# A change to a kernel

A Trainium2 kernel in raw Bass. Each change is traced through the code before it is run; then its result is given, and at the end why.

## The inputs

From the reference program:

~~~python
D_MODEL = 1024
BATCH = 1
SEQ = 256
DEPTH = 2
N_META = 16
NORM_EPS = 1e-6
RWKV_HEADS = 8
RWKV_HEAD_DIM = 64
RWKV_WIDTH = RWKV_HEADS * RWKV_HEAD_DIM
LORA_W = 64
LORA_A = 64
LORA_G = 128
RWKV_IN = 3 * RWKV_WIDTH + LORA_W + LORA_A + LORA_G
GN_EPS = 64e-5
LRU_BLOCKS = 8
LRU_BLOCK = 64
LRU_WIDTH = LRU_BLOCKS * LRU_BLOCK
CONV_WIDTH = 4
LRU_C = 8.0
EVEN_IN = RWKV_IN + 2 * LRU_WIDTH
EVEN_MIX = RWKV_WIDTH + LRU_WIDTH
GLA_HEADS = 4
GLA_DK = 128
GLA_DV = 256
GLA_KEY_WIDTH = GLA_HEADS * GLA_DK
GLA_VAL_WIDTH = GLA_HEADS * GLA_DV
GLA_LORA = 16
GLA_TAU = 16.0
GLA_CHUNK = 64
ODD_IN = 2 * GLA_KEY_WIDTH + 2 * GLA_VAL_WIDTH + GLA_LORA
N_GROUPS = 4
EXPERTS_PER_GROUP = 8
N_EXPERTS = N_GROUPS * EXPERTS_PER_GROUP
TOP_K = 2
EXPERT_FF = 256
N_EVEN = (DEPTH + 1) // 2
N_ODD = DEPTH // 2
kernel_name = 'hybrid_rwkv7_rglru_gla_hmoe'
~~~

The reference program's inputs, by name, type and shape:

~~~text
x: float32 [1, 256, 1024]
meta: float32 [16, 1024]
e_norm: float32 [1, 1024]
e_w_in: float32 [1, 1024, 2816]
e_mu: float32 [1, 1792]
e_decay0: float32 [1, 512]
e_decay_up: float32 [1, 64, 512]
e_iclr0: float32 [1, 512]
e_iclr_up: float32 [1, 64, 512]
e_gate_up: float32 [1, 128, 512]
e_k_k: float32 [1, 512]
e_k_a: float32 [1, 512]
e_r_k: float32 [1, 512]
e_ln_g: float32 [1, 512]
e_ln_b: float32 [1, 512]
e_conv_w: float32 [1, 4, 512]
e_conv_b: float32 [1, 512]
e_lru_wa: float32 [1, 8, 64, 64]
e_lru_ba: float32 [1, 512]
e_lru_wx: float32 [1, 8, 64, 64]
e_lru_bx: float32 [1, 512]
e_lru_lambda: float32 [1, 512]
e_w_out: float32 [1, 1024, 1024]
o_norm: float32 [1, 1024]
o_w_in: float32 [1, 1024, 3088]
o_g_up: float32 [1, 16, 512]
o_g_b: float32 [1, 512]
o_head_gain: float32 [1, 1024]
o_w_out: float32 [1, 1024, 1024]
m_norm: float32 [2, 1024]
m_w_group: float32 [2, 1024, 4]
m_b_group: float32 [2, 4]
m_w_router: float32 [2, 1024, 32]
m_b_router: float32 [2, 32]
m_w_gate: float32 [2, 32, 1024, 256]
m_w_up: float32 [2, 32, 1024, 256]
m_w_down: float32 [2, 32, 256, 1024]
final_norm: float32 [1024]
~~~

## The kernel

This version passes the check below. Parts that the changes do not touch are left out, as marked.

~~~python
from contextlib import ExitStack
import concourse.bass as bass
from concourse import mybir
ALU = mybir.AluOpType
ACT = mybir.ActivationFunctionType
AXX = mybir.AxisListType.X
F32 = mybir.dt.float32
BF16 = mybir.dt.bfloat16
I32 = mybir.dt.int32
U32 = mybir.dt.uint32
P = 128
D = 1024
KD = D // P
META = 16
SEQ = 256
T = META + SEQ
L = 64
NC = 5
TP = NC * L
PAD = TP - T
EPS = 1e-6
GN_EPS = 64e-5
E_IN = 2816
O_IN = 3088
NE = 32
NG = 4
FF = 256
NPAIR = NE // 2
NIT = NPAIR // 2
SLOTS = 64
SLAB = 4 * TP
FAR = 4096.0
TILES = [(META, P), (META + P, P), (0, META)]
PV = {}
# ... lines 35 to 40 left out
NPV = _at
O_GROUPS = [(2048, 16), (0, 256), (256, 256), (512, 256), (768, 256)] + [(1024 + 256 * i, 256) for i in range(4)] \
    + [(2064 + 256 * i, 256) for i in range(4)]
E_TILES = [14, 15, 16, 17, 18, 19, 20, 21, 12, 13, 4, 5, 6, 7, 0, 1, 2, 3, 8, 9, 10, 11]
def program(nc, a, out, y_dram, upto=9):
    ctx = ExitStack()
    with ctx:
        def sb(name, shape, dt=F32):
            return ctx.enter_context(nc.sbuf_tensor(name, shape, dt))
        def sem(name):
            return ctx.enter_context(nc.semaphore(name))
        ps = ctx.enter_context(nc.psum_tensor("ps", [P, 8, 512], F32))
        RA = sb("RA", [P, 12288])
        W = sb("W", [P, 21 * SLAB])
        U = sb("U", [P, 8192])
# ... lines 56 to 59 left out
        id64 = sb("id64", [P, 64])
        before = sb("before", [P, P])
        m_ar = sb("m_ar", [P, 2, L])
        m_lev = sb("m_lev", [P, 6, L])
        reset = sb("reset", [P, SLAB], BF16)
        pv = sb("pv", [P, NPV])
        gains = sb("gains", [P, 4, KD])
        slam = sb("slam", [P, 8, 4])
        omka = sb("omka", [P, 4])
        epsb = sb("epsb", [P, 2])
        dlast = sb("dlast", [P, 4, NC])
        wr = sb("wr", [P, KD, NG + NE])
        np_i = sb("np_i", [P, 2], I32)
        iota_b = sb("iota_b", [P, SLOTS], BF16)
        rev = sb("rev", [P, 8])
        lims = sb("lims", [P, 5])
        tok_i = sb("tok_i", [P, 3], I32)
        tok_l = sb("tok_l", [P, 3], I32)
        tokp = sb("tokp", [P, 2, 3])
        def arr(first, *dims):
            n = 1
            for d in dims:
                n *= d
            v = W[:, first * SLAB:first * SLAB + n]
            names = " ".join("abcdef"[:len(dims)])
            return v.rearrange(f"p ({names}) -> p {names}", **{"abcdef"[i]: d for i, d in enumerate(dims)}) \
                if len(dims) > 1 else v
        block = ctx.enter_context(nc.Block())
        S = {}
        def s(name):
            if name not in S:
                S[name] = sem(name)
            return S[name]
        xtok = U[:, 0:3 * D].rearrange("p (t d) -> p t d", t=3)
        xnE = arr(19, KD, T)
        rT, kT, vT, aT, LW, CUM, EX, KK, KM = (arr(i, 4, TP) for i in range(9))
        AR = arr(9, 4, NC, 2, L)
        Kt, Bt, BV, GT = (arr(i, 4, TP) for i in (11, 12, 13, 14))
        mixT = arr(15, 8, T)
        MA = arr(19, NC, 4, 2, L)
        MB = arr(17, NC, 4, 2, L)
        CT = arr(1, NC, 4, L)
        X, XT, YY = (arr(i, NC, 4, L) for i in (3, 4, 5))
        Vtk, Ktk, Btk = (arr(i, NC, 4, L) for i in (6, 7, 8))
        RH = W[:, 2 * SLAB:2 * SLAB + 256].rearrange("p (j v) -> p j v", j=4)
        nSA = W[:, 2 * SLAB + 256:2 * SLAB + 512].rearrange("p (j v) -> p j v", j=4)
        oT = arr(11, 4, TP)
        ST = W[:, 12 * SLAB:12 * SLAB + 256].rearrange("p (j v) -> p j v", j=4)
        STn = W[:, 12 * SLAB + 256:12 * SLAB + 512].rearrange("p (j v) -> p j v", j=4)
        raw = W[:, 4 * SLAB:4 * SLAB + 4 * 273].rearrange("p (s t) -> p s t", s=4)
        WA, GD, DT = (W[:, 5 * SLAB + i * T:5 * SLAB + (i + 1) * T] for i in range(3))
# ... lines 111 to 125 left out
        EB = arr(18, 4, TP)
        PT = arr(14, 3, 4, L)
# ... lines 128 to 130 left out
        SG = arr(17, 4, FF)
# ... lines 132 to 135 left out
        PLACE = {1: (0, 0), 2: (0, 1), 3: (1, 0), 4: (1, 1), 0: (2, 0)}
        slot_w = [RA[:, 0:12288].rearrange("p (e w) -> p e w", e=2), W[:, 0:12288].rearrange("p (e w) -> p e w", e=2)]
        xpart = U[:, 0:3072].bitcast(BF16).rearrange("p (t x d) -> p t x d", t=2, x=3)
        xmeta = U[0:96, 3072:3584].bitcast(BF16)
# ... lines 140 to 145 left out
        sel = U[:, 6806:6814].rearrange("p (b x) -> p b x", b=2)
        ix = U[:, 6816:6818]
        inext, icur = (U[:, i:i + 2].bitcast(U32) for i in (6820, 6822))
        wnext, wcur = U[:, 6824:6826], U[:, 6826:6828]
        yst = W[:, 12288:14336].rearrange("p (s d) -> p s d", s=2)
        rest = W[:, 14336:17408].rearrange("p (u d) -> p u d", u=6)
        yrow = W[:, 12288:18432].rearrange("p (t x d) -> p t x d", t=3, x=2)
        at = [18432]
        def rt(*dims, dt=F32):
            n = 1
            for d in dims:
                n *= d
            w = n if dt != BF16 else (n + 1) // 2
            v = W[:, at[0]:at[0] + w]
            at[0] += w
            if dt != F32:
                v = v.bitcast(dt)[:, 0:n]
            names = " ".join("abcd"[:len(dims)])
            return v.rearrange(f"p ({names}) -> p {names}", **{"abcd"[i]: d for i, d in enumerate(dims)}) \
                if len(dims) > 1 else v
        rsM = rt(T)
        LG = rt(3, NG + NE)
        BI = rt(NG + NE)
        gmax, gsum, v1, v2, w1, w2 = (rt(3) for _ in range(6))
        eg, ohg, sg4 = rt(3, NG), rt(3, NG), rt(3, NG)
        pe4 = rt(3, NG, 8)
        el, oh1, oh2, s8 = (rt(3, 8) for _ in range(4))
        O1, O2, AA, WT, RM = (rt(3, NE) for _ in range(5))
        RMx = rt(NE)
        cmp5, cmx = rt(5), rt(1)
        VV = rt(3, NPAIR, 12, dt=BF16)
        fnb = arr(0, D)
        fss = rt(2)
        assert at[0] <= 19 * SLAB
        @block.sync
        def _(sp):
            sp_passes = {-1: 0}
            for n, (t0, cnt) in enumerate(TILES):
                src = a["x"][0, t0 - META:t0 - META + cnt, :] if t0 else a["meta"]
                sp.dma_start(xtok[0:cnt, n, :], src).then_inc(s("ld_x"), 16)
            w_in = a["e_w_in"][0].rearrange("(p k) c -> p k c", k=KD)
            for g in range(11):
# ... lines 188 to 193 left out
            def experts(y):
                p0 = sp_passes[y - 1]
                gate, up = (a[key][y].rearrange("e (p k) f -> p e (k f)", k=KD) for key in ("m_w_gate", "m_w_up"))
                down = a["m_w_down"][y].rearrange("e (p k) d -> p e (k d)", k=2)
                def pair(slot, i, it):
                    sp.wait_ge(s("gu_done"), 2 * it + slot + 1)
                    sp.dma_start(slot_w[slot][:, :, 0:2048], gate[:, bass.ds(i, 2), :]).then_inc(s(f"ld_gu{slot}"), 16)
                    sp.dma_start(slot_w[slot][:, :, 2048:4096], up[:, bass.ds(i, 2), :]).then_inc(s(f"ld_gu{slot}"), 16)
                    sp.wait_ge(s("rows_done"), 2 * it + slot + 1)
                    sp.dma_start(slot_w[slot][:, :, 4096:6144], down[:, bass.ds(i, 2), :]).then_inc(s(f"ld_d{slot}"), 16)
                first = p0 * NIT
                pair(0, 0, first)
                sp.wait_ge(s("res_add"), KD * (y + 1))
                pair(1, 2, first)
                with sp.Fori(1, NIT) as n:
                    for slot in range(2):
                        pair(slot, 4 * n + 2 * slot, n + first)
                sp.wait_ge(s("npass"), y + 1)
                passes = sp_passes[y] = sp.value_load(np_i[0:1, y:y + 1], min_val=1, max_val=5)
                with sp.If(passes > 1):
                    with sp.Fori(1, passes) as q:
                        with sp.Fori(0, NIT) as n:
                            for slot in range(2):
                                pair(slot, 4 * n + 2 * slot, (q + p0) * NIT + n)
# ... lines 218 to 230 left out
            sp.wait_ge(s("pe_end"), 2)
            sp.dma_start(fnb, a["final_norm"].rearrange("(o d) -> o d", o=1).broadcast_to([P, D])).then_inc(s("ld_fn"), 16)
            for n in range(2):
                sp.wait_ge(s("out_set"), n + 1)
# ... lines 235 to 237 left out
        def _(act):
            act_passes = {-1: 0}
            n_link = [0]
            def link(ins):
                n_link[0] += 1
                ins.then_inc(s("act_chain"), 1)
                act.wait_ge(s("act_chain"), n_link[0])
# ... lines 245 to 251 left out
            act.dma_start(pvr[PV["conv_w"]:PV["conv_w"] + 16, :],
                          a["e_conv_w"].rearrange("o i (r c) -> (o i r) c", c=P)).then_inc(s("ld_pv"), 16)
            for n, v in enumerate((a["e_norm"][0], a["o_norm"][0], a["m_norm"][0], a["m_norm"][1])):
                act.dma_start(gains[:, n, :], v.rearrange("(p k) -> p k", k=KD)).then_inc(s("ld_gain"), 16)
            act.dma_start(lora[0:64, :], a["e_decay_up"][0]).then_inc(s("ld_lora"), 16)
            act.dma_start(lora[64:128, :], a["e_iclr_up"][0]).then_inc(s("ld_lora"), 16)
            act.dma_start(gup, a["e_gate_up"][0]).then_inc(s("ld_lora"), 16)
            for n, key in enumerate(("e_lru_wa", "e_lru_wx")):
                for h in range(2):
                    act.dma_start(lruw[64 * h:64 * h + 64, n],
                                  a[key][0].rearrange("(j h) i o -> h i j o", h=2)[h]).then_inc(s("ld_lruw"), 16)
            act.wait_ge(s("h_ready"), 5)
            act.wait_ge(s("eps_set"), 1)
            for k in range(KD):
                nc.scalar.activation(sq[:, k], hT[:, k], ACT.Square).then_inc(s("sq0"), 1)
            act.wait_ge(s("aux_done"), 1)
            nc.scalar.activation(rs, ps[:, 4, 0:T], ACT.Sqrt, bias=epsb[:, 0:1], scale=1.0 / D).then_inc(s("aux_evac"), 1)
            act.wait_ge(s("lam_abs"), 1)
            nc.scalar.activation(slam[:, 1], slam[:, 0], ACT.Exp, scale=-1.0).then_inc(s("lam_exp"), 1)
            def evac(n):
                m = E_TILES[n]
                act.wait_ge(s("proj_done"), n + 1)
                src = ps[:, n % 4, 0:T]
                if 14 <= m < 18:
                    dst = xb[:, m - 14, 3:T + 3]
                elif m >= 18:
                    dst = gb[:, m - 18]
                else:
                    i = n - 8
                    if i == 0:
                        act.wait_ge(s("pads_zero"), 1)
                    if i >= 4:
                        act.wait_ge(s("shifted"), i - 3)
                    dst = raw[:, i % 4, 1:T + 1]
                nc.scalar.activation(dst, src, ACT.Copy).then_inc(s("proj_evac"), 1)
            def aux(u, *ins_of):
                act.wait_ge(s("aux_done"), u + 1)
                nc.scalar.activation(*ins_of[:3], **ins_of[3]).then_inc(s("aux_evac"), 1)
            for n in range(10):
                evac(n)
            for g in range(2):
                for j in range(4):
                    u = 1 + 4 * g + j
                    b = PV["ba" if g == 0 else "bx"] + j
                    aux(u, (ga, gi)[g][:, j], ps[:, 4 + u % 4, 0:T], ACT.Sigmoid, dict(bias=pv[:, b:b + 1]))
            act.wait_ge(s("shifted"), 2)
            nc.scalar.activation(WA[0:64, :], WA[0:64, :], ACT.Tanh).then_inc(s("lora_in"), 1)
            nc.scalar.activation(GD[:, :], GD[:, :], ACT.Sigmoid).then_inc(s("lora_in"), 1)
            for n in range(10, 14):
                evac(n)
            act.wait_ge(s("slam_set"), 1)
            act.wait_ge(s("aux_evac"), 9)
            for j in range(4):
                nc.scalar.activation(aa[:, j], ga[:, j], ACT.Exp, scale=slam[:, 5, j:j + 1]).then_inc(s("lru_a"), 1)
            for j in range(4):
                nc.scalar.activation(t1[:, j], ga[:, j], ACT.Tanh, scale=slam[:, 5, j:j + 1]).then_inc(s("lru_a"), 1)
            act.wait_ge(s("lru_in"), 1)
            nc.scalar.activation(t2, t2, ACT.Tanh, scale=0.7978845608028654).then_inc(s("lru_a"), 1)
            act.wait_ge(s("lru_in"), 2)
            nc.scalar.activation(t1, t1, ACT.Sqrt, scale=-1.0).then_inc(s("lru_a"), 1)
            act.wait_ge(s("pads_zero"), 1)
            for j in range(4):
                u = 9 + j
                aux(u, EX[:, j, PAD:TP], ps[:, 4 + u % 4, 0:T], ACT.Sigmoid,
                    dict(bias=pv[:, PV["decay0"] + j:PV["decay0"] + j + 1]))
            for j in range(4):
                u = 13 + j
                aux(u, aT[:, j, PAD:TP], ps[:, 4 + u % 4, 0:T], ACT.Sigmoid,
                    dict(bias=pv[:, PV["iclr0"] + j:PV["iclr0"] + j + 1]))
            for j in range(4):
                u = 17 + j
                act.wait_ge(s("aux_done"), 21)
                aux(u, GT[:, j, PAD:TP], ps[:, 4 + u % 4, 0:T], ACT.Copy, {})
            for n in range(14, 22):
                evac(n)
            for j in range(4):
                u = 21 + j
                aux(u, Kt[:, j], ps[:, 4 + u % 4, 0:TP], ACT.Sqrt, {})
            act.wait_ge(s("cum_set"), 1)
            nc.scalar.activation(EX, LW, ACT.Exp).then_inc(s("exps"), 1)
            act.wait_ge(s("ex_used"), 1)
            nc.scalar.activation(EX, CUM, ACT.Exp).then_inc(s("exps"), 1)
            act.wait_ge(s("ex_used"), 2)
            nc.scalar.activation(EX, CUM, ACT.Exp, scale=-1.0).then_inc(s("exps"), 1)
            for j in range(4):
                u = 25 + j
                aux(u, BV[:, j], ps[:, 4 + u % 4, 0:TP], ACT.Copy, {})
            for c in range(NC):
# ... lines 340 to 342 left out
                nc.scalar.activation(Btk[:, c], ps[:, 3, 256:512].rearrange("p (j v) -> p j v", j=4),
                                     ACT.Copy).then_inc(s("tok_evac"), 1)
            for n in range(5 * NC):
                act.wait_ge(s("y_done"), n + 1)
                nc.scalar.activation(YY[:, n % NC], ps[:, 4 + n % 2, 0:256].rearrange("p (j v) -> p j v", j=4),
                                     ACT.Copy).then_inc(s("y_evac"), 1)
            for c in range(NC):
                act.wait_ge(s("rh_done"), c + 1)
# ... lines 351 to 356 left out
                nc.scalar.activation(oT[:, :, c * L:(c + 1) * L], ps[:, 2, 0:256].rearrange("p (j v) -> p j v", j=4),
                                     ACT.Copy).then_inc(s("o_evac"), 1)
            for j in range(4):
                u = 29 + j
                aux(u, LW[:, j, 0:T], ps[:, 4 + u % 4, 0:T], ACT.Copy, dict(scale=1.0 / L))
            for j in range(4):
                u = 33 + j
                aux(u, CUM[:, j, 0:T], ps[:, 4 + u % 4, 0:T], ACT.Sqrt, dict(bias=epsb[:, 1:2], scale=1.0 / L))
            def norm(i, dst, scratch, after):
                act.wait_ge(s(after[0]), after[1])
                for k in range(KD):
                    nc.scalar.activation(sq[:, k], hT[:, k], ACT.Square).then_inc(s("nsq"), 1)
                act.wait_ge(s("nss"), i)
                nc.scalar.activation(scratch, ps[:, 7, 0:T], ACT.Sqrt, bias=epsb[:, 0:1], scale=1.0 / D) \
                    .then_inc(s("nrs"), 1)
            def experts(y):
                p0 = act_passes[y - 1]
                norm(2 * y + 1, xnE, rsM, ("res_add", KD * (y + 1)))
                act.dma_start(wr[:, :, 0:NG], a["m_w_group"][y].rearrange("(p k) c -> p k c", k=KD)).then_inc(s("ld_wr"), 16)
                act.dma_start(wr[:, :, NG:], a["m_w_router"][y].rearrange("(p k) c -> p k c", k=KD)).then_inc(s("ld_wr"), 16)
                act.dma_start(BI[:, 0:NG], a["m_b_group"][y:y + 1, :].broadcast_to([P, NG])).then_inc(s("ld_bi"), 16)
                act.dma_start(BI[:, NG:], a["m_b_router"][y:y + 1, :].broadcast_to([P, NE])).then_inc(s("ld_bi"), 16)
                for n, (t0, cnt) in enumerate(TILES):
                    act.wait_ge(s("row_tr"), 3 * y + n + 1)
                    if n == 2:
                        act.wait_ge(s("xm_set"), y + 1)
                    for hf in range(2):
                        src, c = ps[0:cnt, 2 * n + hf, :], slice(hf * 512, hf * 512 + 512)
                        dst = xpart[:, n, 0, c] if n < 2 else xmeta[0:META, c]
                        nc.scalar.activation(dst, src, ACT.Copy).then_inc(s("part1"), 1)
                for n in range(3):
                    for hf in range(2):
                        act.wait_ge(s("rest1"), 6 * y + 2 * n + hf + 1)
                        c = slice(hf * 512, hf * 512 + 512)
                        dst = xpart[:, n, 1, c] if n < 2 else xmeta[32:32 + META, c]
                        nc.scalar.activation(dst, rest[0:TILES[n][1], 2 * n + hf], ACT.Copy).then_inc(s("part2"), 1)
                act.wait_ge(s("route_in"), 2 * y + 1)
                nc.scalar.activation(eg, eg, ACT.Exp).then_inc(s("route_exp"), 1)
                act.wait_ge(s("route_in"), 2 * y + 2)
                nc.scalar.activation(w2, w2, ACT.Exp).then_inc(s("route_exp"), 1)
                act.wait_ge(s("npass"), y + 1)
                passes = act_passes[y] = act.value_load(np_i[0:1, y:y + 1], min_val=1, max_val=5)
                def gathered(it):
                    act.wait_ge(s("g_done"), it + 1)
                    for b in range(2):
                        ins = nc.scalar.activation(xgT[:, 2 * b:2 * b + 2], ps[:, b, :].rearrange("p (k t) -> p k t", k=2),
                                                   ACT.Copy)
                    ins.then_inc(s("xga"), 1)
                def tables(it):
                    act.wait_ge(s("tb_done"), it + 1)
                    nc.scalar.activation(tbs, ps[:, 5, 256:278].rearrange("p (b x) -> p b x", b=2), ACT.Copy) \
                        .then_inc(s("tb_evac"), 1)
                def step(it, more):
                    for b in range(2):
# ... lines 411 to 418 left out
                        nc.scalar.activation(hidT, ps[:, 5, 0:FF].rearrange("p (k t) -> p k t", k=2),
                                             ACT.Copy).then_inc(s("hte"), 1)
                        act.wait_ge(s("rows_done"), i + 3)
                        act.wait_ge(s("idx_set"), i + 1)
# ... lines 423 to 431 left out
                act.wait_ge(s("scat"), y + 1)
                for n, (t0, cnt) in enumerate(TILES):
                    for x in range(2):
                        act.dma_start(yrow[0:cnt, n, x, :], y_dram[x * T + t0:x * T + t0 + cnt, :]) \
                            .then_inc(s(f"ld_y{n}"), 16)
            act.sem_inc(s("ya"), 1)
            experts(0)
            if upto < 2:
                return
            act.dma_start(gupO[:, :], a["o_g_up"][0]).then_inc(s("ld_gupO"), 16)
            norm(2, xnO, rsO, ("h_ready", 10))
            for n in range(29):
                act.wait_ge(s("oproj"), n + 1)
                b = ps[:, n % 4]
                if n == 0:
                    args = (gdT, b[0:16, 0:T], ACT.Copy)
                elif n < 5:
                    args = (qO[:, n - 1, PAD:TP], b[:, 0:T], ACT.Copy)
                elif n < 9:
                    args = (kO[:, n - 5, PAD:TP], b[:, 0:T], ACT.Copy)
                elif n < 21:
                    g, t = (n - 9) // 3, (n - 9) % 3
# ... lines 454 to 470 left out
            act.wait_ge(s("cu_set"), 1)
            nc.scalar.activation(EB, CU, ACT.Exp).then_inc(s("ge"), 1)
            act.wait_ge(s("kd_in"), 1)
            nc.scalar.activation(EA, EA, ACT.Exp).then_inc(s("ge"), 1)
            for i in range(6):
                act.wait_ge(s("lev_in"), i + 1)
                e = (EB, EA)[i % 2]
                nc.scalar.activation(e, e, ACT.Exp).then_inc(s("lev_e"), 1)
                if i == 0:
                    act.wait_ge(s("kdt_done"), 1)
# ... lines 481 to 485 left out
            for i in range(NC):
                act.wait_ge(s("og_done"), i + 1)
                nc.scalar.activation(oG[:, :, i * L:(i + 1) * L], ps[:, i % 2, :].rearrange("p (x t) -> p x t", x=8),
                                     ACT.Copy).then_inc(s("og_evac"), 1)
            act.wait_ge(s("og_evac"), NC)
            for x in range(8):
# ... lines 492 to 503 left out
        def _(pool):
            pool_passes = {-1: 0}
            n_link = [0]
            def link(ins):
                n_link[0] += 1
                ins.then_inc(s("pool_chain"), 1)
                pool.wait_ge(s("pool_chain"), n_link[0])
            def keep(dst, src, pattern, base, mult=1, op=ALU.is_ge):
                link(pool.affine_select(out=dst, in_=src, pattern=pattern, compare_op=op, fill=0.0, base=base,
                                        channel_multiplier=mult))
# ... lines 514 to 534 left out
            for b in range(2):
                pool.sem_inc(s(f"y_free{b}"), 1)
            pool.iota(iota_b[:, :], [[1, SLOTS]], base=0, channel_multiplier=0, allow_small_or_imprecise_dtypes=True)
            for i in range(8):
                pool.memset(rev[:, i:i + 1], float(8 - i))
            for i in range(5):
                pool.memset(lims[:, i:i + 1], float(SLOTS * i))
            for n, (t0, _) in enumerate(TILES):
                link(pool.iota(tok_i[:, n:n + 1], [[1, 1]], base=t0, channel_multiplier=1))
            pool.sem_inc(s("consts"), 1)
            def experts(y):
                p0 = pool_passes[y - 1]
                pool.wait_ge(s("npass"), y + 1)
                passes = pool_passes[y] = pool.value_load(np_i[0:1, y:y + 1], min_val=1, max_val=5)
                last_out = pool.to_reg(2 * T - 1)
                with pool.Fori(0, passes) as q:
                    with pool.Fori(0, NIT) as n:
                        it = (q + p0) * NIT + n
                        for b in range(2):
                            pool.wait_ge(s("ya"), 2 * it + b + 2)
                            pool.wait_ge(s("yd"), 2 * it + b + 2)
                            pool.sem_inc(s("pool_go"), 1)
                            pool.indirect_dma_start(out=y_dram, out_offset=bass.IndirectOffsetOnAxis(ap=icur[:, b:b + 1], axis=0),
                                                    in_=yst[:, b, :], in_offset=None,
                                                    bounds_check=last_out, oob_is_err=False).then_inc(s(f"y_st{b}"), 16)
                        for b in range(2):
                            pool.wait_ge(s(f"y_st{b}"), it * 16 + 16)
                            pool.sem_inc(s(f"y_free{b}"), 1)
                pool.sem_inc(s("scat"), 1)
# ... lines 564 to 566 left out
        def _(pe):
# ... lines 568 to 587 left out
            def proj(n):
                if n >= 4:
                    pe.wait_ge(s("proj_evac"), n - 3)
                if n % 2 == 0:
                    g = n // 2
                    pe.wait_ge(s(f"ld_w{g % 6}"), 16 * (g // 6 + 1))
                for k in range(KD):
                    if n == 0:
                        pe.wait_ge(s("xn0"), k + 1)
                    ins = pe.matmul(ps[:, n % 4, 0:T], wring[:, (n // 2) % 6, k, (n % 2) * P:(n % 2) * P + P],
                                    xnE[:, k], start=(k == 0), stop=(k == KD - 1))
                ins.then_inc(s("proj_done"), 1)
            def aux(u, *pairs, n=T):
                if u >= 5:
                    pe.wait_ge(s("aux_evac"), u - 3)
                for out_rows, lhs, rhs in pairs:
                    ins = pe.matmul(ps[out_rows, 4 + u % 4, 0:n], lhs, rhs, start=True, stop=True)
                ins.then_inc(s("aux_done"), 1)
            full = slice(0, P)
            for n in range(10):
                proj(n)
            pe.wait_ge(s("aux_evac"), 1)
            pe.wait_ge(s("conv"), 1)
            pe.wait_ge(s("ld_lruw"), 64)
            for g in range(2):
                for j in range(4):
                    aux(1 + 4 * g + j, *[(slice(64 * h, 64 * h + 64), lruw[64 * h:64 * h + 64, g, j],
                                          xc[64 * h:64 * h + 64, j]) for h in range(2)])
            for n in range(10, 14):
                proj(n)
            pe.wait_ge(s("ld_lora"), 48)
            pe.wait_ge(s("lora_in"), 2)
            for g in range(2):
                r = slice(64 * g, 64 * g + 64)
                for j in range(4):
                    aux(9 + 4 * g + j, (full, lora[r, j * P:(j + 1) * P], WA[r, :]))
            for j in range(4):
                aux(17 + j, (full, gup[:, j * P:(j + 1) * P], GD[:, :]))
            for n in range(14, 22):
                proj(n)
            pe.wait_ge(s("delta_in"), 1)
            pe.wait_ge(s("consts"), 2)
            for j in range(4):
                aux(21 + j, (full, onesbd[:, :], Bt[:, j]), n=TP)
            pe.wait_ge(s("delta_in"), 2)
# ... lines 633 to 679 left out
                def heads(bank, *terms):
                    for j in range(4):
                        for i, (lhs, rhs) in enumerate(terms):
                            for h in range(2):
                                r = slice(64 * h, 64 * h + 64)
                                ins = pe.matmul(ps[r, bank, j * L:(j + 1) * L], lhs(r, j), rhs(r, j),
                                                start=(i == 0), stop=(i == len(terms) - 1))
                    return ins
# ... lines 688 to 706 left out
            def out_proj(y):
                pe.wait_ge(s("ld_wout"), 16 * (y + 1))
                pe.wait_ge(s("mix_ready"), y + 1)
                for m in range(KD):
                    if m >= 4:
                        pe.wait_ge(s("res_add"), KD * y + m - 3)
                    for k in range(8):
                        ins = pe.matmul(ps[:, m % 4, 0:T], wout[:, k, m::KD], mixT[:, k], start=(k == 0), stop=(k == 7))
                    ins.then_inc(s("res_done"), 1)
            def norm(i):
                for k in range(KD):
                    pe.wait_ge(s("nsq"), 8 * i + k - 7)
                    ins = pe.matmul(ps[:, 7, 0:T], ones[:, :], sq[:, k], start=(k == 0), stop=(k == KD - 1))
                ins.then_inc(s("nss"), 1)
            def experts(y):
                p0 = pe_passes[y - 1]
                norm(2 * y + 1)
                pe.wait_ge(s("xn"), KD * (2 * y + 1))
                pe.wait_ge(s("ld_wr"), 32 * (y + 1))
                for m in range(2):
                    for n, (t0, cnt) in enumerate(TILES):
# ... lines 728 to 739 left out
                M = META
# ... lines 741 to 749 left out
                passes = pe_passes[y] = pe.value_load(np_i[0:1, y:y + 1], min_val=1, max_val=5)
                pe.wait_ge(s("part2"), 6 * y + 6)
                pe.wait_ge(s("part3"), 6 * y + 6)
                def gather(it, n, ks):
                    for k in ks:
# ... lines 755 to 916 left out
        def _(v):
            v_passes = {-1: 0}
            n_link = [0]
            def link(ins):
                n_link[0] += 1
                ins.then_inc(s("dve_chain"), 1)
                v.wait_ge(s("dve_chain"), n_link[0])
            def col(name, j):
                return pv[:, PV[name] + j:PV[name] + j + 1]
# ... lines 926 to 985 left out
            tt(t2, t2, gb, ALU.mult).then_inc(s("lru_in"), 1)
            def shift(i, dst, m):
                v.wait_ge(s("proj_evac"), 9 + i)
                q = raw[:, i % 4]
                link(tt(DT, q[:, 0:T], q[:, 1:T + 1], ALU.subtract))
                stt(out=dst, in0=DT, scalar=col("mu", m), in1=q[:, 1:T + 1], op0=ALU.mult, op1=ALU.add) \
                    .then_inc(s("shifted"), 1)
                v.wait_ge(s("shifted"), i + 1)
            shift(0, WA, 12)
            shift(1, GD, 13)
            for j in range(4):
                shift(2 + j, kT[:, j, PAD:TP], 4 + j)
            v.wait_ge(s("lru_a"), 8)
            link(tt(xb[:, :, 0:T], aa, aa, ALU.mult))
            stt(out=t1, in0=xb[:, :, 0:T], scalar=1.0, in1=t1, op0=ALU.add, op1=ALU.mult).then_inc(s("lru_in"), 1)
            v.wait_ge(s("lru_a"), 9)
            link(stt(out=t2, in0=t2, scalar=1.0, in1=gb, op0=ALU.add, op1=ALU.mult))
            link(tt(gi, gi, xc, ALU.mult))
            v.wait_ge(s("lru_a"), 10)
            link(tt(gi, gi, t1, ALU.mult))
            for j in range(4):
                last = v.tensor_tensor_scan(hh[:, j], aa[:, j], gi[:, j], 0.0, ALU.mult, ALU.add)
            link(last)
            link(stt(out=mixT[:, 4:8], in0=hh, scalar=0.5, in1=t2, op0=ALU.mult, op1=ALU.mult))
            for j in range(4):
                shift(6 + j, rT[:, j, PAD:TP], j)
            for j in range(4):
                shift(10 + j, vT[:, j, PAD:TP], 8 + j)
            for j in range(4):
                last = v.tensor_scalar(KK[:, j], kT[:, j], col("k_k", j), None, ALU.mult)
            link(last)
            tt(Bt, KK, KK, ALU.mult).then_inc(s("delta_in"), 1)
            v.wait_ge(s("aux_evac"), 17)
            link(v.tensor_scalar(LW, EX, -0.6065306597126334, None, ALU.mult))
            link(v.tensor_tensor_scan(CUM.rearrange("p j t -> p (j t)"), reset[:, :], LW.rearrange("p j t -> p (j t)"),
                                      0.0, ALU.mult, ALU.add))
            tt(LW, CUM, LW, ALU.subtract).then_inc(s("cum_set"), 1)
            v.wait_ge(s("aux_evac"), 25)
            link(v.tensor_scalar(Kt, Kt, 1e-12, None, ALU.max))
# ... lines 1025 to 1032 left out
            def ch(x):
                return x.rearrange("p j (c t) -> p (j c) t", t=L)
# ... lines 1035 to 1048 left out
            def over(m, n):
                return m[:, None, :].to_broadcast([P, n, m.shape[-1]]) if len(m.shape) == 2 else None
# ... lines 1051 to 1060 left out
            def wide(m):
                return m.unsqueeze(1).to_broadcast([P, 4 * NC, L])
# ... lines 1063 to 1065 left out
            def couple(lev, c):
                return tt(CT[:, c], MA[:, c, :, 0], m_lev[:, lev].unsqueeze(1).to_broadcast([P, 4, L]), ALU.mult)
            for c in range(NC):
                couple(1, c).then_inc(s("x_set"), 1)
            for n in range(5 * NC):
# ... lines 1071 to 1079 left out
                else:
                    tt(XT[:, c], XT[:, c], z, ALU.subtract).then_inc(s("z_used"), 1)
            v.wait_ge(s("pm_done"), NC)
            v.memset(ST, 0.0).then_inc(s("st_set"), 1)
# ... lines 1084 to 1108 left out
            v.sem_inc(s("yd"), 1)
            def res_add(y):
                for m in range(KD):
                    v.wait_ge(s("res_done"), KD * y + m + 1)
                    tt(hT[:, m], hT[:, m], ps[:, m % 4, 0:T], ALU.add).then_inc(s("res_add"), 1)
                v.wait_ge(s("res_add"), KD * (y + 1))
            def norm(i, gain, scratch, dst):
                v.wait_ge(s("nrs"), i)
                link(v.reciprocal(scratch, scratch))
                for k in range(KD):
                    stt(out=dst[:, k], in0=hT[:, k], scalar=gains[:, gain, k:k + 1], in1=scratch,
                        op0=ALU.mult, op1=ALU.mult).then_inc(s("xn"), 1)
            def wide3(x, n):
                return x.unsqueeze(2).to_broadcast([P, 3, n])
            def first_max(dst, src, top, n, tmp):
                link(tt(tmp, src, wide3(top, n), ALU.is_equal))
                link(tt(tmp, tmp, rev[:, 8 - n:].unsqueeze(1).to_broadcast([P, 3, n]), ALU.mult))
                link(v.tensor_reduce(gsum, tmp, AXX, ALU.max))
                link(tt(dst, tmp, wide3(gsum, n), ALU.is_equal))
            def experts(y):
                p0 = v_passes[y - 1]
                v.memset(xmeta, 0.0).then_inc(s("xm_set"), 1)
                norm(2 * y + 1, 2 + y, rsM, xnE)
                for n, (_, cnt) in enumerate(TILES):
                    for hf in range(2):
                        v.wait_ge(s("part1"), 6 * y + 2 * n + hf + 1)
                        c = slice(hf * 512, hf * 512 + 512)
                        one = xpart[:, n, 0, c] if n < 2 else xmeta[0:META, c]
                        tt(rest[0:cnt, 2 * n + hf], ps[0:cnt, 2 * n + hf, :], one, ALU.subtract).then_inc(s("rest1"), 1)
                v.wait_ge(s("lg_done"), y + 1)
                v.wait_ge(s("ld_bi"), 32 * (y + 1))
                link(v.memset(LG, 0.0))
                for n, (_, cnt) in enumerate(TILES):
                    ins = tt(LG[0:cnt, n], ps[0:cnt, 6, n * 36:n * 36 + 36], BI[0:cnt], ALU.add)
                link(ins)
                link(v.tensor_reduce(gmax, LG[:, :, 0:NG], AXX, ALU.max))
                tt(eg, LG[:, :, 0:NG], wide3(gmax, NG), ALU.subtract).then_inc(s("route_in"), 1)
                first_max(ohg, LG[:, :, 0:NG], gmax, NG, sg4)
                link(tt(pe4, LG[:, :, NG:].rearrange("p t (g e) -> p t g e", g=NG),
                        ohg.unsqueeze(3).to_broadcast([P, 3, NG, 8]), ALU.mult))
                link(v.tensor_reduce(el, pe4.rearrange("p t g e -> p t e g"), AXX, ALU.add))
                link(v.tensor_reduce(v1, el, AXX, ALU.max))
                first_max(oh1, el, v1, 8, s8)
                link(stt(out=el, in0=oh1, scalar=-3e38, in1=el, op0=ALU.mult, op1=ALU.add))
                link(v.tensor_reduce(v2, el, AXX, ALU.max))
                tt(w2, v2, v1, ALU.subtract).then_inc(s("route_in"), 1)
                first_max(oh2, el, v2, 8, s8)
                v.wait_ge(s("route_exp"), 2 * y + 1)
                link(v.tensor_reduce(gsum, eg, AXX, ALU.add))
                v.wait_ge(s("route_exp"), 2 * y + 2)
                link(v.tensor_scalar(w1, w2, 1.0, None, ALU.add))
                link(tt(w1, w1, gsum, ALU.mult))
                link(v.reciprocal(w1, w1))
                link(tt(w2, w2, w1, ALU.mult))
                for o, oh in ((O1, oh1), (O2, oh2)):
                    for g in range(NG):
                        ins = tt(o[:, :, 8 * g:8 * g + 8], oh, ohg[:, :, g:g + 1].to_broadcast([P, 3, 8]), ALU.mult)
                link(ins)
                tt(AA, O1, O2, ALU.add).then_inc(s("A_set"), 1)
                link(tt(WT, O1, wide3(w1, NE), ALU.mult))
                link(tt(pe4.rearrange("p t g e -> p t (g e)"), O2, wide3(w2, NE), ALU.mult))
                link(tt(WT, WT, pe4.rearrange("p t g e -> p t (g e)"), ALU.add))
                for n, (_, cnt) in enumerate(TILES):
                    for hf in range(2):
                        v.wait_ge(s("part2"), 6 * y + 2 * n + hf + 1)
                        c = slice(hf * 512, hf * 512 + 512)
                        two = xpart[:, n, 1, c] if n < 2 else xmeta[32:32 + META, c]
                        three = xpart[:, n, 2, c] if n < 2 else xmeta[64:64 + META, c]
                        tt(three, rest[0:cnt, 2 * n + hf], two, ALU.subtract).then_inc(s("part3"), 1)
                pw = pe4.rearrange("p t g e -> p t (g e)")
                cols = VV.rearrange("p t i x -> p (t i) x")
                wt = WT.rearrange("p t (i x) -> p (t i) x", x=2)
                w4 = pw.rearrange("p t (i x) -> p (t i) x", x=2)
                o2 = O2.rearrange("p t (i x) -> p (t i) x", x=2)
                for n in range(3):
# ... lines 1184 to 1206 left out
                def onehot(n):
                    for t in range(2):
                        tt(Rb[:, t].rearrange("p (e c) -> p e c", e=4), iota_b[:, :].unsqueeze(1).to_broadcast([P, 4, SLOTS]),
                           RM[:, t, bass.ds(4 * n, 4)].unsqueeze(2).to_broadcast([P, 4, SLOTS]), ALU.is_equal)
                    tt(Rm.rearrange("p (e c) -> p e c", e=4), iota_b[0:96, :].unsqueeze(1).to_broadcast([96, 4, SLOTS]),
                       RMx[0:96, bass.ds(4 * n, 4)].unsqueeze(2).to_broadcast([96, 4, SLOTS]), ALU.is_equal) \
                        .then_inc(s("R_set"), 1)
                def gathered(it):
                    v.wait_ge(s("g_done"), it + 1)
                    for b in range(2):
                        ins = v.tensor_copy(xgT[:, 4 + 2 * b:6 + 2 * b], ps[:, 2 + b, :].rearrange("p (k t) -> p k t", k=2))
                    ins.then_inc(s("xgd"), 1)
# ... lines 1219 to 1276 left out
            for i in range(5):
# ... lines 1278 to 1282 left out
                else:
                    dst, src = hT[:, :, 0:META], ps[:, 4, 0:P].rearrange("p (k t) -> p k t", k=8)
                tt(dst, dst, src, ALU.add).then_inc(s("h_ready"), 1)
            if upto < 2:
                return
# ... lines 1288 to 1304 left out
            tt(EA.rearrange("p j (c t) -> p (j c) t", t=L), cc[:, :, L - 1:L].to_broadcast([P, 4 * NC, L]), cc,
               ALU.subtract).then_inc(s("kd_in"), 1)
            v.wait_ge(s("oproj_evac"), 9)
            v.wait_ge(s("ge"), 1)
# ... lines 1309 to 1313 left out
            def halves(x, m):
                return flat(x).rearrange("p (b x r) -> p b x r", x=2, r=m)
            def level_in(i):
                m = L >> (i + 1)
                nb = SLAB // (2 * m)
                e, c = halves((EB, EA)[i % 2], m), halves(CU, m)
                ref = c[:, :, 0, m - 1:m].to_broadcast([P, nb, m])
                tt(e[:, :, 0], ref, c[:, :, 0], ALU.subtract)
                tt(e[:, :, 1], c[:, :, 1], ref, ALU.subtract).then_inc(s("lev_in"), 1)
            def pt_add(i):
                v.wait_ge(s("pt_done"), i + 1)
                mask = id64[:, :] if i == 0 else m_lev[:, 6 - i]
                for rows, sl, bk, n in ((slice(0, P), slice(0, 2), 2 * (i % 2), 8), (slice(0, 64), slice(2, 3), 2 * (i % 2) + 1, 4)):
                    dst = (PT if i == 0 else PTt)[rows, sl].rearrange("p s h t -> p (s h) t")
                    mk = mask[rows].unsqueeze(1).to_broadcast([rows.stop, n, L])
                    ins = tt(dst, ps[rows, bk, 0:n * L].rearrange("p (x t) -> p x t", t=L), mk, ALU.mult)
                ins.then_inc(s("pt_used"), 1)
                v.wait_ge(s("pt_used"), i + 1)
                if i:
                    tt(PT[:, 0:2], PT[:, 0:2], PTt[:, 0:2], ALU.add)
                    link(tt(PT[0:64, 2], PT[0:64, 2], PTt[0:64, 2], ALU.add))
# ... lines 1335 to 1384 left out
_INS = ['x', 'meta', 'e_norm', 'e_w_in', 'e_mu', 'e_decay0', 'e_decay_up', 'e_iclr0', 'e_iclr_up', 'e_gate_up', 'e_k_k',
# ... lines 1386 to 1388 left out
def kernel(**inputs):
# ... lines 1390 to 1394 left out
    for name in _INS:
        x = _np.ascontiguousarray(inputs[name])
        arrays[f"in_{name}_dram"] = x
        args[name] = nc.dram_tensor(f"in_{name}_dram", x.shape, mybir.dt.from_np(x.dtype), kind="ExternalInput").ap()
    out = nc.dram_tensor("out_0_dram", (1, SEQ, D), F32, kind="ExternalOutput").ap()
    y_rows = nc.dram_tensor("y_rows", (2 * T, D), F32).ap()
# ... lines 1401 to 1404 left out
~~~

## The check

Each version is built for the chip and then run in the instruction-level simulator with its race detector on. The run must end, and the outputs must be finite and agree with the reference within bounds. A version can fail by a data race, a semaphore race, a deadlock, NaN or inf, wrong values, a read of memory that it has not written, or a refusal by the build. The simulator fills memory that was never written with NaN and refuses most reads of bytes that still belong to an earlier tile.

## Change 1, to the kernel above

~~~diff
--- before.py
+++ after.py
@@ -69,6 +69,7 @@
         epsb = sb("epsb", [P, 2])
         dlast = sb("dlast", [P, 4, NC])
         wr = sb("wr", [P, KD, NG + NE])
+        BI = sb("BI", [P, NG + NE])
         np_i = sb("np_i", [P, 2], I32)
         iota_b = sb("iota_b", [P, SLOTS], BF16)
         rev = sb("rev", [P, 8])
@@ -149,6 +150,7 @@
         wnext, wcur = U[:, 6824:6826], U[:, 6826:6828]
         yst = W[:, 12288:14336].rearrange("p (s d) -> p s d", s=2)
         rest = W[:, 14336:17408].rearrange("p (u d) -> p u d", u=6)
+        AT = [slice(0, P), slice(0, P), slice(32, 32 + META)]
         yrow = W[:, 12288:18432].rearrange("p (t x d) -> p t x d", t=3, x=2)
         at = [18432]
         def rt(*dims, dt=F32):
@@ -165,7 +167,6 @@
                 if len(dims) > 1 else v
         rsM = rt(T)
         LG = rt(3, NG + NE)
-        BI = rt(NG + NE)
         gmax, gsum, v1, v2, w1, w2 = (rt(3) for _ in range(6))
         eg, ohg, sg4 = rt(3, NG), rt(3, NG), rt(3, NG)
         pe4 = rt(3, NG, 8)
@@ -260,6 +261,12 @@
                 for h in range(2):
                     act.dma_start(lruw[64 * h:64 * h + 64, n],
                                   a[key][0].rearrange("(j h) i o -> h i j o", h=2)[h]).then_inc(s("ld_lruw"), 16)
+            def load_router(y):
+                act.dma_start(wr[:, :, 0:NG], a["m_w_group"][y].rearrange("(p k) c -> p k c", k=KD)).then_inc(s("ld_wr"), 16)
+                act.dma_start(wr[:, :, NG:], a["m_w_router"][y].rearrange("(p k) c -> p k c", k=KD)).then_inc(s("ld_wr"), 16)
+                act.dma_start(BI[:, 0:NG], a["m_b_group"][y:y + 1, :].broadcast_to([P, NG])).then_inc(s("ld_bi"), 16)
+                act.dma_start(BI[:, NG:], a["m_b_router"][y:y + 1, :].broadcast_to([P, NE])).then_inc(s("ld_bi"), 16)
+            load_router(0)
             act.wait_ge(s("h_ready"), 5)
             act.wait_ge(s("eps_set"), 1)
             for k in range(KD):
@@ -297,8 +304,7 @@
             act.wait_ge(s("shifted"), 2)
             nc.scalar.activation(WA[0:64, :], WA[0:64, :], ACT.Tanh).then_inc(s("lora_in"), 1)
             nc.scalar.activation(GD[:, :], GD[:, :], ACT.Sigmoid).then_inc(s("lora_in"), 1)
-            for n in range(10, 14):
-                evac(n)
+            evac(10)
             act.wait_ge(s("slam_set"), 1)
             act.wait_ge(s("aux_evac"), 9)
             for j in range(4):
@@ -307,8 +313,12 @@
                 nc.scalar.activation(t1[:, j], ga[:, j], ACT.Tanh, scale=slam[:, 5, j:j + 1]).then_inc(s("lru_a"), 1)
             act.wait_ge(s("lru_in"), 1)
             nc.scalar.activation(t2, t2, ACT.Tanh, scale=0.7978845608028654).then_inc(s("lru_a"), 1)
+            evac(11)
+            evac(12)
             act.wait_ge(s("lru_in"), 2)
             nc.scalar.activation(t1, t1, ACT.Sqrt, scale=-1.0).then_inc(s("lru_a"), 1)
+            for n in range(13, 18):
+                evac(n)
             act.wait_ge(s("pads_zero"), 1)
             for j in range(4):
                 u = 9 + j
@@ -322,7 +332,7 @@
                 u = 17 + j
                 act.wait_ge(s("aux_done"), 21)
                 aux(u, GT[:, j, PAD:TP], ps[:, 4 + u % 4, 0:T], ACT.Copy, {})
-            for n in range(14, 22):
+            for n in range(18, 22):
                 evac(n)
             for j in range(4):
                 u = 21 + j
@@ -363,19 +373,15 @@
                 u = 33 + j
                 aux(u, CUM[:, j, 0:T], ps[:, 4 + u % 4, 0:T], ACT.Sqrt, dict(bias=epsb[:, 1:2], scale=1.0 / L))
             def norm(i, dst, scratch, after):
-                act.wait_ge(s(after[0]), after[1])
                 for k in range(KD):
+                    act.wait_ge(s(after[0]), after[1] + (k if after[0] == "res_add" else 0))
                     nc.scalar.activation(sq[:, k], hT[:, k], ACT.Square).then_inc(s("nsq"), 1)
                 act.wait_ge(s("nss"), i)
                 nc.scalar.activation(scratch, ps[:, 7, 0:T], ACT.Sqrt, bias=epsb[:, 0:1], scale=1.0 / D) \
                     .then_inc(s("nrs"), 1)
             def experts(y):
                 p0 = act_passes[y - 1]
-                norm(2 * y + 1, xnE, rsM, ("res_add", KD * (y + 1)))
-                act.dma_start(wr[:, :, 0:NG], a["m_w_group"][y].rearrange("(p k) c -> p k c", k=KD)).then_inc(s("ld_wr"), 16)
-                act.dma_start(wr[:, :, NG:], a["m_w_router"][y].rearrange("(p k) c -> p k c", k=KD)).then_inc(s("ld_wr"), 16)
-                act.dma_start(BI[:, 0:NG], a["m_b_group"][y:y + 1, :].broadcast_to([P, NG])).then_inc(s("ld_bi"), 16)
-                act.dma_start(BI[:, NG:], a["m_b_router"][y:y + 1, :].broadcast_to([P, NE])).then_inc(s("ld_bi"), 16)
+                norm(2 * y + 1, xnE, rsM, ("res_add", KD * y + 1))
                 for n, (t0, cnt) in enumerate(TILES):
                     act.wait_ge(s("row_tr"), 3 * y + n + 1)
                     if n == 2:
@@ -383,17 +389,20 @@
                     for hf in range(2):
                         src, c = ps[0:cnt, 2 * n + hf, :], slice(hf * 512, hf * 512 + 512)
                         dst = xpart[:, n, 0, c] if n < 2 else xmeta[0:META, c]
+                        if n == 2:
+                            nc.scalar.activation(xmeta[32:32 + META, c], src, ACT.Copy)
+                        nc.scalar.activation(rest[AT[n], 2 * n + hf], src, ACT.Copy)
                         nc.scalar.activation(dst, src, ACT.Copy).then_inc(s("part1"), 1)
+                act.wait_ge(s("route_in"), 2 * y + 1)
+                nc.scalar.activation(eg, eg, ACT.Exp).then_inc(s("route_exp"), 1)
+                act.wait_ge(s("route_in"), 2 * y + 2)
+                nc.scalar.activation(w2, w2, ACT.Exp).then_inc(s("route_exp"), 1)
                 for n in range(3):
                     for hf in range(2):
                         act.wait_ge(s("rest1"), 6 * y + 2 * n + hf + 1)
                         c = slice(hf * 512, hf * 512 + 512)
                         dst = xpart[:, n, 1, c] if n < 2 else xmeta[32:32 + META, c]
-                        nc.scalar.activation(dst, rest[0:TILES[n][1], 2 * n + hf], ACT.Copy).then_inc(s("part2"), 1)
-                act.wait_ge(s("route_in"), 2 * y + 1)
-                nc.scalar.activation(eg, eg, ACT.Exp).then_inc(s("route_exp"), 1)
-                act.wait_ge(s("route_in"), 2 * y + 2)
-                nc.scalar.activation(w2, w2, ACT.Exp).then_inc(s("route_exp"), 1)
+                        nc.scalar.activation(dst, rest[AT[n], 2 * n + hf], ACT.Copy).then_inc(s("part2"), 1)
                 act.wait_ge(s("npass"), y + 1)
                 passes = act_passes[y] = act.value_load(np_i[0:1, y:y + 1], min_val=1, max_val=5)
                 def gathered(it):
@@ -438,6 +447,7 @@
             experts(0)
             if upto < 2:
                 return
+            load_router(1)
             act.dma_start(gupO[:, :], a["o_g_up"][0]).then_inc(s("ld_gupO"), 16)
             norm(2, xnO, rsO, ("h_ready", 10))
             for n in range(29):
@@ -544,6 +554,25 @@
             pool.sem_inc(s("consts"), 1)
             def experts(y):
                 p0 = pool_passes[y - 1]
+                for n, (_, cnt) in enumerate(TILES):
+                    for hf in range(2):
+                        pool.wait_ge(s("part1"), 6 * y + 2 * n + hf + 1)
+                        if n == 2:
+                            pool.wait_ge(s("rest1"), 6 * y + 2 * n + hf)
+                        c = slice(hf * 512, hf * 512 + 512)
+                        one = xpart[:, n, 0, c] if n < 2 else xmeta[32:32 + META, c]
+                        pool.tensor_tensor(rest[AT[n], 2 * n + hf], rest[AT[n], 2 * n + hf], one, ALU.subtract) \
+                            .then_inc(s("rest1"), 1)
+                pool.wait_ge(s("rest1"), 6 * y + 6)
+                for n, (_, cnt) in enumerate(TILES):
+                    for hf in range(2):
+                        pool.wait_ge(s("part2"), 6 * y + 2 * n + hf + 1)
+                        if n == 2:
+                            pool.wait_ge(s("part3"), 6 * y + 2 * n + hf)
+                        c = slice(hf * 512, hf * 512 + 512)
+                        two = xpart[:, n, 1, c] if n < 2 else xmeta[32:32 + META, c]
+                        three = xpart[:, n, 2, c] if n < 2 else xmeta[64:64 + META, c]
+                        pool.tensor_tensor(three, rest[AT[n], 2 * n + hf], two, ALU.subtract).then_inc(s("part3"), 1)
                 pool.wait_ge(s("npass"), y + 1)
                 passes = pool_passes[y] = pool.value_load(np_i[0:1, y:y + 1], min_val=1, max_val=5)
                 last_out = pool.to_reg(2 * T - 1)
@@ -613,7 +642,7 @@
                 for j in range(4):
                     aux(1 + 4 * g + j, *[(slice(64 * h, 64 * h + 64), lruw[64 * h:64 * h + 64, g, j],
                                           xc[64 * h:64 * h + 64, j]) for h in range(2)])
-            for n in range(10, 14):
+            for n in range(10, 18):
                 proj(n)
             pe.wait_ge(s("ld_lora"), 48)
             pe.wait_ge(s("lora_in"), 2)
@@ -623,7 +652,7 @@
                     aux(9 + 4 * g + j, (full, lora[r, j * P:(j + 1) * P], WA[r, :]))
             for j in range(4):
                 aux(17 + j, (full, gup[:, j * P:(j + 1) * P], GD[:, :]))
-            for n in range(14, 22):
+            for n in range(18, 22):
                 proj(n)
             pe.wait_ge(s("delta_in"), 1)
             pe.wait_ge(s("consts"), 2)
@@ -993,19 +1022,21 @@
                 v.wait_ge(s("shifted"), i + 1)
             shift(0, WA, 12)
             shift(1, GD, 13)
-            for j in range(4):
-                shift(2 + j, kT[:, j, PAD:TP], 4 + j)
+            shift(2, kT[:, 0, PAD:TP], 4)
             v.wait_ge(s("lru_a"), 8)
             link(tt(xb[:, :, 0:T], aa, aa, ALU.mult))
             stt(out=t1, in0=xb[:, :, 0:T], scalar=1.0, in1=t1, op0=ALU.add, op1=ALU.mult).then_inc(s("lru_in"), 1)
+            shift(3, kT[:, 1, PAD:TP], 5)
             v.wait_ge(s("lru_a"), 9)
             link(stt(out=t2, in0=t2, scalar=1.0, in1=gb, op0=ALU.add, op1=ALU.mult))
             link(tt(gi, gi, xc, ALU.mult))
+            shift(4, kT[:, 2, PAD:TP], 6)
             v.wait_ge(s("lru_a"), 10)
             link(tt(gi, gi, t1, ALU.mult))
             for j in range(4):
                 last = v.tensor_tensor_scan(hh[:, j], aa[:, j], gi[:, j], 0.0, ALU.mult, ALU.add)
             link(last)
+            shift(5, kT[:, 3, PAD:TP], 7)
             link(stt(out=mixT[:, 4:8], in0=hh, scalar=0.5, in1=t2, op0=ALU.mult, op1=ALU.mult))
             for j in range(4):
                 shift(6 + j, rT[:, j, PAD:TP], j)
@@ -1129,17 +1160,11 @@
                 p0 = v_passes[y - 1]
                 v.memset(xmeta, 0.0).then_inc(s("xm_set"), 1)
                 norm(2 * y + 1, 2 + y, rsM, xnE)
-                for n, (_, cnt) in enumerate(TILES):
-                    for hf in range(2):
-                        v.wait_ge(s("part1"), 6 * y + 2 * n + hf + 1)
-                        c = slice(hf * 512, hf * 512 + 512)
-                        one = xpart[:, n, 0, c] if n < 2 else xmeta[0:META, c]
-                        tt(rest[0:cnt, 2 * n + hf], ps[0:cnt, 2 * n + hf, :], one, ALU.subtract).then_inc(s("rest1"), 1)
                 v.wait_ge(s("lg_done"), y + 1)
                 v.wait_ge(s("ld_bi"), 32 * (y + 1))
                 link(v.memset(LG, 0.0))
                 for n, (_, cnt) in enumerate(TILES):
-                    ins = tt(LG[0:cnt, n], ps[0:cnt, 6, n * 36:n * 36 + 36], BI[0:cnt], ALU.add)
+                    ins = tt(LG[0:cnt, n], ps[0:cnt, 6, n * 36:n * 36 + 36], BI[0:cnt, :], ALU.add)
                 link(ins)
                 link(v.tensor_reduce(gmax, LG[:, :, 0:NG], AXX, ALU.max))
                 tt(eg, LG[:, :, 0:NG], wide3(gmax, NG), ALU.subtract).then_inc(s("route_in"), 1)
@@ -1168,13 +1193,6 @@
                 link(tt(WT, O1, wide3(w1, NE), ALU.mult))
                 link(tt(pe4.rearrange("p t g e -> p t (g e)"), O2, wide3(w2, NE), ALU.mult))
                 link(tt(WT, WT, pe4.rearrange("p t g e -> p t (g e)"), ALU.add))
-                for n, (_, cnt) in enumerate(TILES):
-                    for hf in range(2):
-                        v.wait_ge(s("part2"), 6 * y + 2 * n + hf + 1)
-                        c = slice(hf * 512, hf * 512 + 512)
-                        two = xpart[:, n, 1, c] if n < 2 else xmeta[32:32 + META, c]
-                        three = xpart[:, n, 2, c] if n < 2 else xmeta[64:64 + META, c]
-                        tt(three, rest[0:cnt, 2 * n + hf], two, ALU.subtract).then_inc(s("part3"), 1)
                 pw = pe4.rearrange("p t g e -> p t (g e)")
                 cols = VV.rearrange("p t i x -> p (t i) x")
                 wt = WT.rearrange("p t (i x) -> p (t i) x", x=2)
~~~

### Trace

1. Hunks in order:
 - `BI` becomes its own `[P, 36]` tensor and leaves the `rt` chain.
 - `AT` puts the meta tile of `rest` on partitions 32:48.
 - `load_router(y)` issues the `wr` and `BI` DMAs at the start for y=0 and after `experts(0)` for y=1.
 - ACT evacuations 10 to 21 are interleaved with the LRU activations.
 - `norm` on ACT waits per k.
 - ACT copies PSUM to `rest` and a second `one` to `xmeta[32:48]`; the two routing Exps move ahead of part2.
 - Pool takes both subtractions (`rest1`, `part3`) from DVE.
 - PE issues proj 10..17 before aux 9.
 - DVE interleaves shifts 2..5 with the LRU work and loses two loops.

2. `BI`: it holds 144 bytes per partition; the full total cannot be formed because lines 56 to 59, among others, are left out. Names in the `rt` chain slide down 36 words: `gmax` starts at 18432+272+108 = 18812. Its old occupant was the `BI` DMA, which now lands elsewhere. `mixT` (19200..21376) lies under the chain, but DVE writes those names only after `res_add` and `lg_done`, when `out_proj` has read it. The end moves down, so the assert holds.

3. Router loads: is `wr` overwritten while y=0 still reads it? `load_router(1)` follows `act.wait_ge(s("scat"), y + 1)`. `scat` comes after Pool waited `npass`, which follows the routing that consumed both `wr` and `BI`. Waits want 32, then 64, and each y contributes exactly 32 to each of `ld_wr` and `ld_bi`. The early pair targets dedicated tensors with no previous user.

4. Deadlock in the projection interleave, by hand. `evac(10)` needs `proj_done` 11. DVE `shift(2)` wants `proj_evac` 11: met. ACT gives `lru_a` 8, waits `lru_in` 1 (the earlier t2 product), gives 9, then `evac(11)`, and `evac(12)` with `shifted` 1. Only then does it wait `lru_in` 2, which DVE gives after shift 2 and `lru_a` 8.
 DVE `shift(3)` wants `proj_evac` 12 and `shift(4)` wants 13; both evacuations precede ACT's wait. ACT gives `lru_a` 10. DVE scans, and `shift(5)` wants `proj_evac` 14, from `evac(13)`, which needs `shifted` 2. `evac(14)`..`evac(17)` need `shifted` 3, 4, 5, 6, the last from shift 5, which needs only evac 13. No cycle.

5. PE side: proj 14 wants `proj_evac` 11, proj 15 wants 12, proj 17 wants 14. None waits on an aux. Ring slots: groups 7 and 8 use slots 1 and 2 with `ld_w` 32; the refills were ahead of their matmuls already, though the sync waits are left out. Banks: proj 0..3, aux 4..7, disjoint. `evac(18)` wants `shifted` 7, from shift 6, which wants `proj_evac` 15, given before aux 9. Shift 10 wants 19, given by evac 18. The chain ends cleanly.

6. Raw slots: evac 12 overwrites slot 0 after shift 0 finished; evac 16 overwrites slot 0 again after `shifted` 5, which is shift 4's slot. Evac 17 uses slot 1 after shift 5. `DT` is reused by shifts that each wait for their own `shifted`. `kT` was live across the LRU arithmetic before, so its rows overlap none of the LRU operands. `hh` is behind `link(last)`, and the later `link` still closes `mixT[:, 4:8]`.

7. ACT norm: y=0 gives waits of 1, 2, .., 8; y=1 gives 9..16. `hT[:, k]` is read after its own add, while DVE adds to other k. New overlap: `sq[:, k]` is written while PE still reads `wout` and `mixT` for later m. Does `sq` share bytes with either? The definitions of `sq` and `wout` are left out, so this is not decided by a printed line; it remains as doubt. PE takes `nsq` in its own order after `out_proj`, and bank 7 is separate from banks 0..3. For `h_ready` the added term is 0.

8. New ACT writes of `rest` (W 14336..17408). Old residents there are slabs 11 to 13, including `oT`. ACT writes after `row_tr`, which comes after PE's norm of y and so after every `res_add`; DVE's older reads lie before those. The copies without an increment are followed on ACT, a strict FIFO, by the one that carries `part1`. Source banks 0..5 are read only by ACT now. Could PE refill them early because the DVE read vanished? `rest1` 6 implies every `part1`; `A_set` sits behind `route_exp` 2y+2, which ACT issues after all its bank reads. Both old routes still cover it.

9. Meta tile values: ACT waits `xm_set`, writes `one` into `xmeta[32:48]`, the fp32 row into `rest[32:48]`, then `one` into `xmeta[0:16]` with `part1`. Pool computes rest minus one in place, both inputs on partition 32. ACT overwrites `xmeta[32:48, c]` with `two` only after `rest1` 6y+5+hf, so Pool has used that half. Pool then reads `two` after `part2` and writes `xmeta[64:80]`. Same arithmetic as before, fp32 minus bf16.

10. Pool legality: all operands are in SBUF, so the PSUM ban is respected. Output starts at 64 and inputs at 32 in the last subtraction. The Trainium skill's "GPSIMD Engine Reference" says cores are not ordered with each other across consecutive instructions; here no Pool instruction reads 64:80 afterwards, and the in-place `rest` units are each read again only after `part2`, itself behind `rest1`. Whether differing output partitions are refused on Pool, the Trainium skill does not say.

11. Waits and counts: each of `rest1` and `part3` gets six increments per y from Pool alone. Trip n=2, hf=0 waits `rest1` 6y+4, already issued by Pool; n=2, hf=1 waits 6y+5. No self-lock. ACT's `route_in` waits now precede part2: DVE reaches them from `lg_done` and `ld_bi` with no `part2` wait left before them. PE's logit lines are partly left out, but the printed wait on `part2` and `part3` comes after `npass` is read.

12. Consumers after Pool's `rest` reads: `yrow` overlaps `rest`, yet those DMAs follow `scat`, which Pool raises only behind its `ya` and `yd` waits, and the rows these count come after PE's wait on `part3` 6y+6. `xmeta` memset at y=1 comes after PE used the y=0 parts, which waited `part3` 6. Does a DVE scratch such as `Rb` lie over `rest`, formerly safe by DVE's own `dve_chain` waits? Its definition is left out.

13. Weighing: no printed line yields a failure. The riskiest new access is Pool's read of `xmeta[32:48]` against ACT's rewrite with `two`, closed by `act.wait_ge(s("rest1"), 6 * y + 2 * n + hf + 1)`. Residual doubt lies in the unseen placement of `sq` against `wout`, and in Pool's output quadrant. The forecast is a pass.

Verdict before the run: it passes the check (chance of passing: 75 in 100).

### Result

The version passed the check.

## Why change 1 passed

A near version was refused by the build:

~~~text
ValueError: I-1173 (InstTensorTensor): ins[0], tensor 'ps', is in PSUM, which the Pool engine (nc.gpsimd) cannot read or write, and the compiler refuses it. Issue this instruction on nc.vector or nc.scalar, or give it a tensor in SBUF
  line 1407, in kernel: program(nc, args, out, y_rows)
  line 506, in program: @block.gpsimd
  line 582, in _: experts(y)
  line 555, in experts: pool.tensor_tensor(rest[0:cnt, 2 * n + hf], ps[0:cnt, 2 * n + hf, :], one, ALU.subtract) \
~~~

From that version to this one (the hunks that bear on the fault; 7 others are left out):

~~~diff
--- before.py
+++ after.py
@@ -150,4 +151,5 @@
         yst = W[:, 12288:14336].rearrange("p (s d) -> p s d", s=2)
         rest = W[:, 14336:17408].rearrange("p (u d) -> p u d", u=6)
+        AT = [slice(0, P), slice(0, P), slice(32, 32 + META)]
         yrow = W[:, 12288:18432].rearrange("p (t x d) -> p t x d", t=3, x=2)
         at = [18432]
@@ -387,5 +390,12 @@
                         src, c = ps[0:cnt, 2 * n + hf, :], slice(hf * 512, hf * 512 + 512)
                         dst = xpart[:, n, 0, c] if n < 2 else xmeta[0:META, c]
+                        if n == 2:
+                            nc.scalar.activation(xmeta[32:32 + META, c], src, ACT.Copy)
+                        nc.scalar.activation(rest[AT[n], 2 * n + hf], src, ACT.Copy)
                         nc.scalar.activation(dst, src, ACT.Copy).then_inc(s("part1"), 1)
+                act.wait_ge(s("route_in"), 2 * y + 1)
+                nc.scalar.activation(eg, eg, ACT.Exp).then_inc(s("route_exp"), 1)
+                act.wait_ge(s("route_in"), 2 * y + 2)
+                nc.scalar.activation(w2, w2, ACT.Exp).then_inc(s("route_exp"), 1)
                 for n in range(3):
                     for hf in range(2):
@@ -393,9 +403,5 @@
                         c = slice(hf * 512, hf * 512 + 512)
                         dst = xpart[:, n, 1, c] if n < 2 else xmeta[32:32 + META, c]
-                        nc.scalar.activation(dst, rest[0:TILES[n][1], 2 * n + hf], ACT.Copy).then_inc(s("part2"), 1)
-                act.wait_ge(s("route_in"), 2 * y + 1)
-                nc.scalar.activation(eg, eg, ACT.Exp).then_inc(s("route_exp"), 1)
-                act.wait_ge(s("route_in"), 2 * y + 2)
-                nc.scalar.activation(w2, w2, ACT.Exp).then_inc(s("route_exp"), 1)
+                        nc.scalar.activation(dst, rest[AT[n], 2 * n + hf], ACT.Copy).then_inc(s("part2"), 1)
                 act.wait_ge(s("npass"), y + 1)
                 passes = act_passes[y] = act.value_load(np_i[0:1, y:y + 1], min_val=1, max_val=5)
@@ -551,15 +558,20 @@
                     for hf in range(2):
                         pool.wait_ge(s("part1"), 6 * y + 2 * n + hf + 1)
+                        if n == 2:
+                            pool.wait_ge(s("rest1"), 6 * y + 2 * n + hf)
                         c = slice(hf * 512, hf * 512 + 512)
-                        one = xpart[:, n, 0, c] if n < 2 else xmeta[0:META, c]
-                        pool.tensor_tensor(rest[0:cnt, 2 * n + hf], ps[0:cnt, 2 * n + hf, :], one, ALU.subtract) \
+                        one = xpart[:, n, 0, c] if n < 2 else xmeta[32:32 + META, c]
+                        pool.tensor_tensor(rest[AT[n], 2 * n + hf], rest[AT[n], 2 * n + hf], one, ALU.subtract) \
                             .then_inc(s("rest1"), 1)
+                pool.wait_ge(s("rest1"), 6 * y + 6)
                 for n, (_, cnt) in enumerate(TILES):
                     for hf in range(2):
                         pool.wait_ge(s("part2"), 6 * y + 2 * n + hf + 1)
+                        if n == 2:
+                            pool.wait_ge(s("part3"), 6 * y + 2 * n + hf)
                         c = slice(hf * 512, hf * 512 + 512)
                         two = xpart[:, n, 1, c] if n < 2 else xmeta[32:32 + META, c]
                         three = xpart[:, n, 2, c] if n < 2 else xmeta[64:64 + META, c]
-                        pool.tensor_tensor(three, rest[0:cnt, 2 * n + hf], two, ALU.subtract).then_inc(s("part3"), 1)
+                        pool.tensor_tensor(three, rest[AT[n], 2 * n + hf], two, ALU.subtract).then_inc(s("part3"), 1)
                 pool.wait_ge(s("npass"), y + 1)
                 passes = pool_passes[y] = pool.value_load(np_i[0:1, y:y + 1], min_val=1, max_val=5)
~~~

The easiest place to break was moving both subtractions from the Vector engine to Pool. The first one used `ps[0:cnt, 2 * n + hf, :]` directly. The message states the deciding rule: a Pool instruction may not have an operand in PSUM. The skill's PSUM page says the same.

The near version issued `pool.tensor_tensor(rest[0:cnt, 2 * n + hf], ps[0:cnt, 2 * n + hf, :], one, ALU.subtract)` and was refused for `ins[0], tensor 'ps'`. This version first issues `nc.scalar.activation(rest[AT[n], 2 * n + hf], src, ACT.Copy)`. Pool then subtracts in place, with both inputs in SBUF.

The staging copy carries no increment. The following ACT copy increments `part1`, and ACT is strict FIFO, so Pool's wait on `part1` covers both.

In the meta tile, the inputs start together at partition 32: `rest[32:48]` and a second copy in `xmeta[32:48]`. That copy is later overwritten with `two`. ACT's wait on `rest1` at 6y+5+hf holds each overwrite until Pool has used that half. Pool's own waits on `rest1` and `part3` order its instructions where the start partition changes. What their absence would do is not run.

The trace in hindsight. The forecast was right. Step 10 decided it with "all operands are in SBUF", supported by steps 8 and 9 on the staging copy and the reuse of `xmeta[32:48]`. Step 1 overstates one hunk: only evacuations 10 to 12 lie between the LRU activations. Evacuations 13 to 17 follow the last of them, and 18 to 21 stay after aux 20. Step 4 traces the order of 10 to 17 correctly, so the forecast does not rest on that slip.

Steps 5, 7, 8 and 12 leaned partly on left-out lines: the sync refills, the place of `sq`, the increments of `row_tr`, and the place of `Rb`. The pass settles these as far as the simulator's race detector sees. It also shows that the build accepts a Pool output starting at 64 with inputs starting at 32, which step 10 left open. What these accesses do on a chip is not shown by the run.

To carry over. When elementwise work moves to Pool, check each operand for PSUM. If a copy to SBUF is added, check that the semaphore Pool waits on comes from that copy or a later one on the same FIFO engine, and that reused staging bytes wait for Pool's read.
